# A change to a kernel

A Trainium2 kernel in Tile for eight cores. Each change is traced through the code before it is run; then its result is given, and at the end why.

## The inputs

From the reference program:

~~~python
D_MODEL = 1024
BATCH = 1
SEQ = 512
DEPTH = 2
HEAD_DIM = 64
A_Q_HEADS = 8
A_KV_HEADS = 2
A_GROUP = A_Q_HEADS // A_KV_HEADS
A_WINDOW = 128
A_BLOCK = 128
B_HEADS = 8
GRID_W = 64
NA_KH = 8
NA_KW = 16
RET_HEADS = 8
RET_DK = D_MODEL // RET_HEADS
RET_DV = 2 * D_MODEL // RET_HEADS
RET_CHUNK = 128
D_FF = 4 * D_MODEL
N_EVEN = (DEPTH + 1) // 2
N_ODD = DEPTH // 2
EVEN_SPLITS = (A_Q_HEADS * HEAD_DIM, A_KV_HEADS * HEAD_DIM, A_KV_HEADS * HEAD_DIM,
               B_HEADS * HEAD_DIM, B_HEADS * HEAD_DIM, B_HEADS * HEAD_DIM)
EVEN_IN = sum(EVEN_SPLITS)
EVEN_MIX = (A_Q_HEADS + B_HEADS) * HEAD_DIM
ODD_SPLITS = (RET_HEADS * RET_DK, RET_HEADS * RET_DK, RET_HEADS * RET_DV, RET_HEADS * RET_DV)
ODD_IN = sum(ODD_SPLITS)
ODD_MIX = RET_HEADS * RET_DV
RMS_EPS = 1e-6
GN_EPS = 1e-5
kernel_name = 'hybrid_swa_natten_retention_encoder'
_drawn_inputs = setup_float32
def setup_float32(seed: int = 0) -> dict:
    key = jax.random.key(0)
    ks = jax.random.split(key, 20)
    f32 = jnp.float32
    def nrm(k, shape, scale):
        return jax.random.normal(k, shape, f32) * scale
    def gain(k, shape):
        return 1.0 + 0.02 * jax.random.normal(k, shape, f32)
    hr = jnp.arange(RET_HEADS, dtype=f32)
    gamma = 1.0 - 2.0 ** (-5.0 - hr)
    base_logit = jnp.log(gamma) - jnp.log1p(-gamma)
    return {
        'x': nrm(ks[0], (BATCH, SEQ, D_MODEL), 1.0),
        'attn_norm_e': gain(ks[1], (N_EVEN, D_MODEL)),
        'w_in_e': nrm(ks[2], (N_EVEN, D_MODEL, EVEN_IN), D_MODEL ** -0.5),
        'q_norm_a': gain(ks[3], (N_EVEN, HEAD_DIM)),
        'k_norm_a': gain(ks[4], (N_EVEN, HEAD_DIM)),
        'sink_a': nrm(ks[5], (N_EVEN, A_Q_HEADS), 0.5),
        'q_norm_b': gain(ks[6], (N_EVEN, HEAD_DIM)),
        'k_norm_b': gain(ks[7], (N_EVEN, HEAD_DIM)),
        'rpb_b': nrm(ks[8], (N_EVEN, B_HEADS, 2 * NA_KH - 1, 2 * NA_KW - 1), 0.02),
        'w_out_e': nrm(ks[9], (N_EVEN, EVEN_MIX, D_MODEL), EVEN_MIX ** -0.5),
        'ret_norm_o': gain(ks[10], (N_ODD, D_MODEL)),
        'w_in_o': nrm(ks[11], (N_ODD, D_MODEL, ODD_IN), D_MODEL ** -0.5),
        'decay_fwd_o': base_logit[None] + nrm(ks[12], (N_ODD, RET_HEADS), 0.05),
        'decay_bwd_o': base_logit[None] + nrm(ks[13], (N_ODD, RET_HEADS), 0.05),
        'ret_gn_o': gain(ks[14], (N_ODD, ODD_MIX)),
        'w_out_o': nrm(ks[15], (N_ODD, ODD_MIX, D_MODEL), ODD_MIX ** -0.5),
        'mlp_norm': gain(ks[16], (DEPTH, D_MODEL)),
        'w_mlp_in': nrm(ks[17], (DEPTH, D_MODEL, D_FF), D_MODEL ** -0.5),
        'w_mlp_out': nrm(ks[18], (DEPTH, D_FF, D_MODEL), D_FF ** -0.5),
    }
def setup_float32(seed=0):
    import zlib
    import numpy as np
    out = dict(_drawn_inputs(seed))
    spreads = {}
    factors = {'attn_norm_e': 6.672,
     'q_norm_a': 8.0,
     'k_norm_a': 8.0,
     'sink_a': 8.0,
     'q_norm_b': 8.0,
     'k_norm_b': 8.0,
     'rpb_b': 8.0,
     'ret_norm_o': 3.334,
     'ret_gn_o': 22.415,
     'mlp_norm': 7.427}
    for name, (base, spread) in spreads.items():
        noise = np.random.default_rng([zlib.crc32(name.encode()), seed]).standard_normal(out[name].shape)
        drawn = base * np.exp(spread * noise) if base else spread * noise
        out[name] = __import__('jax').numpy.asarray(drawn.astype(out[name].dtype))
    for name, factor in factors.items():
        out[name] = (out[name] * factor).astype(out[name].dtype)
    return out
def setup_inputs():
    return {k: jnp.asarray(v).astype(jnp.bfloat16) for k, v in setup_float32(0).items()}
~~~

## The kernel

This version passes the check below.

~~~python
import math
import ml_dtypes
import numpy as np
import concourse.bass as bass
from concourse import mybir
BF = mybir.dt.bfloat16
FH = mybir.dt.float16
F32 = mybir.dt.float32
AF = mybir.ActivationFunctionType
OP = mybir.AluOpType
AX = mybir.AxisListType
GROUP = [list(range(8))]
NEG = -1e30
def input_shard_spec():
    c = ("core_a", "core_b", "hbm")
    return {
        "sink_a": (None, c),
        "rpb_b": (None, c, None, None),
        "decay_fwd_o": (None, c),
        "decay_bwd_o": (None, c),
        "ret_gn_o": (None, c),
        "w_mlp_in": (None, None, c),
        "w_mlp_out": (None, c, None),
        "w_out_o": (None, c, None),
    }
def _tables():
    p = np.arange(128)[:, None]
    rel = np.arange(384)[None, :] - 128 - p
    alibi = np.stack([np.where(np.abs(rel) <= 128, -(2.0 ** -(h + 1)) * np.abs(rel), NEG) for h in range(8)])
    cl = (127 - np.arange(128)) % 16
    masks = []
    for t, w0 in enumerate((0, 8, 24, 32)):
        c = 16 * t + cl
        cs = np.clip(c - 8, 0, 48)
        kc = w0 + np.arange(32)
        ok = (kc[None] >= cs[:, None]) & (kc[None] < cs[:, None] + 16)
        masks.append(np.broadcast_to(np.where(ok, 0.0, NEG)[:, None, :], (128, 8, 32)))
    masks = np.stack(masks, 1).reshape(128, 1024)
    return alibi.astype(ml_dtypes.bfloat16), masks.astype(ml_dtypes.bfloat16)
W0 = (0, 8, 24, 32)
WOFF = (16, 8, 8, 0)
def kernel(tc, ins, outs):
    nc = tc.nc
    alibi_np, masks_np = _tables()
    alibi_d = nc.inline_tensor(alibi_np, name="alibi_d")
    masks_d = nc.inline_tensor(masks_np, name="masks_d")
    rp_d = nc.dram_tensor("rp_scratch", [15, 16, 48], BF)
    x = ins["x"][0]
    out = outs[0][0]
    def after(dma, ins):
        info = mybir.DependencyInfo(mybir.DependencyClass.Sync, mybir.DependencyReason.DATA)
        tc.add_manual_dep(dma.ins, ins.ins.name, info, reason="pace the weight loads")
    sb = tc.sbuf_pool(name="sb", bufs=1)
    wk = tc.sbuf_pool(name="wk", bufs=2)
    pmm = tc.psum_pool(name="pmm", bufs=4)
    ptp = tc.psum_pool(name="ptp", bufs=2)
    pac = tc.psum_pool(name="pac", bufs=2)
    with sb as sb, wk as wk, pmm as pmm, ptp as ptp, pac as pac:
        T = lambda shape, dt, name: sb.tile(shape, dt, name=name)
        early_ctx = tc.sbuf_pool(name="early", bufs=1)
        early = early_ctx.__enter__()
        TE = lambda shape, dt, name: early.tile(shape, dt, name=name)
        mm = lambda: pmm.tile([128, 512], F32, name="mm")
        acc512 = lambda: pac.tile([128, 512], F32, name="ac")
        acc_tile = lambda: acc512()[:, 0:256].rearrange("p (k t) -> p k t", t=32)
        V, S, P, G = nc.vector, nc.scalar, nc.tensor, nc.gpsimd
        act = S.activation
        xs = TE([128, 4, 1024], BF, "xs")
        def load_x(n, eng):
            eng.dma_start(out=xs[:, n, :], in_=x[n * 128:(n + 1) * 128, :])
        load_x(0, nc.sync)
        load_x(2, nc.sync)
        gsA = T([8, 128], BF, "gsA")
        gsQ = T([2, 128], BF, "gsQ")
        gsB = T([26, 128], BF, "gsB")
        rps = T([15, 64], BF, "rps")
        scal = T([128, 3], BF, "scal")
        fold = lambda nm: ins[nm].rearrange("o (k p) -> (o k) p", p=128)
        V.memset(rps[:], 0.0)
        load_x(1, S)
        S.dma_start(out=gsA[:], in_=fold("attn_norm_e"))
        load_x(3, S)
        S.dma_start(out=rps[:, 16:47], in_=ins["rpb_b"][0, 0])
        S.preload_act_table_set("natural_log_exp_and_others")
        sq128 = lambda dt, nm: T([128, 128], dt, nm)
        ident, flip, blk, o1024, o256, identh = (sq128(FH if nm == "identh" else BF, nm)[:] for nm in ("ident", "flip", "blk", "o1024", "o256", "identh"))
        idi = TE([128, 2, 128], F32, "idi")
        G.iota(idi[:, 0], [[1, 128]], base=0, channel_multiplier=-1, allow_small_or_imprecise_dtypes=True)
        G.iota(idi[:, 1], [[1, 128]], base=-127, channel_multiplier=1, allow_small_or_imprecise_dtypes=True)
        pid = nc.sync.partition_id()
        for r0, a, b in ((0, "q_norm_a", "q_norm_b"), (1, "k_norm_a", "k_norm_b")):
            G.dma_start(out=gsQ[r0:r0 + 1, 0:64], in_=ins[a][:, :])
            G.dma_start(out=gsQ[r0:r0 + 1, 64:128], in_=ins[b][:, :])
        kA = TE([128, 512], FH, "kA")
        kB = TE([128, 512], FH, "kB")
        vA = TE([128, 4, 128], BF, "vA")
        vB = TE([128, 8, 128], BF, "vB")
        G.memset(kA[64:128, :], 0.0)
        G.memset(kB[0:64, :], 0.0)
        G.memset(vA[:, :, 64:128], 0.0)
        G.memset(vB[:, :, 0:64], 0.0)
        wrp = TE([128, 8, 48], BF, "wrp")
        base = rp_d[:, :, :]
        win = TE([128, 8, 384], BF, "win")
        w_in = ins["w_in_e"][0].rearrange("(k p) n -> p k n", p=128)
        kv = (pid >> 2) * 64
        def load_win(c):
            for i, off in list(enumerate((pid * 64, 768 + pid * 64, 512 + kv, 1280 + pid * 64, 640 + kv, 1792 + pid * 64)))[2 * c:2 * c + 2]:
                nc.sync.dma_start(out=win[:, :, i * 64:(i + 1) * 64], in_=w_in[:, :, bass.ds(off, 64)])
        load_win(0)
        rwin = bass.AP(rps[:].tensor, rps[:].offset, [rps[:].ap[0], [1, 16], [1, 48]])
        nc.sync.dma_start(out=rp_d[:, :, :], in_=rwin)
        load_win(1)
        load_win(2)
        ali = TE([128, 384], BF, "ali")
        nc.sync.dma_start(out=ali[:], in_=alibi_d[bass.ds(pid, 1), :, :].rearrange("o p n -> (o p) n"))
        nc.sync.dma_start(out=scal[:, 0:1], in_=ins["sink_a"][0:1, 0:1].partition_broadcast(128))
        msk = TE([128, 4, 8, 32], BF, "msk")
        nc.sync.dma_start(out=msk[:], in_=masks_d[:, :].rearrange("p (t r c) -> p t r c", t=4, r=8))
        src = bass.AP(base.tensor, 0, [[48, 128], [768, 8], [1, 48]])
        wrp_dma = nc.sync.dma_start(out=wrp[:], in_=src)
        xo = TE([64, 1024], BF, "xo")
        nc.sync.dma_start(out=xo[:], in_=x[bass.ds(pid * 64, 64), :])
        for i, nm in ((1, "decay_fwd_o"), (2, "decay_bwd_o")):
            nc.sync.dma_start(out=scal[:, i:i + 1], in_=ins[nm][0:1, 0:1].partition_broadcast(128))
        for r0, nr, nm in ((0, 8, "ret_norm_o"), (8, 16, "mlp_norm"), (24, 2, "ret_gn_o")):
            nc.sync.dma_start(out=gsB[r0:r0 + nr, :], in_=fold(nm))
        wo = T([128, 8, 1024], BF, "wo")
        w_oe = ins["w_out_e"][0].rearrange("(g r p) n -> g p r n", g=2, p=64)
        for g in range(2):
            dma = nc.sync.dma_start(out=wo[g * 64:(g + 1) * 64, :, :], in_=w_oe[g])
            after(dma, wrp_dma)
        w1, w2 = [None, None], [None, None]
        def load_mlp(l, w12):
            w1v = w12[:, 0:4, :].rearrange("p a (b n) -> p (a b) n", n=512)
            w2v = w12[:, 4:8, :]
            w1[l] = w1v
            w2[l] = w2v
            s1 = ins["w_mlp_in"][l].rearrange("(k p) n -> p k n", p=128)
            s2 = ins["w_mlp_out"][l].rearrange("(k p) n -> p k n", p=128)
            return [
                *(nc.sync.dma_start(out=w1v[:, 4 * i:4 * i + 4], in_=s1[:, 4 * i:4 * i + 4]) for i in range(2)),
                *(nc.sync.dma_start(out=w2v[:, 2 * i:2 * i + 2], in_=s2[:, 2 * i:2 * i + 2]) for i in range(2)),
            ]
        load_mlp(0, sb.tile([128, 8, 1024], BF, name="w12a", tag="w12a"))
        wio_b = T([128, 8, 768], BF, "wio")
        w_io = ins["w_in_o"][0].rearrange("(k p) n -> p k n", p=128)
        woo = T([128, 2, 1024], BF, "woo")
        def load_wio(c0, n, off):
            return nc.sync.dma_start(out=wio_b[:, :, c0:c0 + n], in_=w_io[:, :, bass.ds(off, n)])
        load_wio(0, 128, pid * 128)
        load_wio(128, 128, 1024 + pid * 128)
        load0 = [
            load_wio(256, 256, 2048 + pid * 256),
            load_wio(512, 256, 4096 + pid * 256),
            nc.sync.dma_start(out=woo[:], in_=ins["w_out_o"][0].rearrange("(c p) n -> p c n", p=128)),
        ]
        part = [T([128, 8, 8, 32], BF, f"part{h}") for h in range(2)]
        prec = [T([128, 8, 8, 32], BF, f"prec{h}") for h in range(2)]
        oa = [T([128, 8, 32], BF, f"oa{h}") for h in range(2)]
        orc = [T([128, 8, 32], BF, f"orc{h}") for h in range(2)]
        o2 = [T([128, 2, 256], BF, f"o2{h}") for h in range(2)]
        xg = [[T([128, 8, 32], FH if a == 1 else BF, f"xg{a}{h}") for h in range(2)] for a in range(2)]
        xga = [[T([128, 8, 8, 32], FH if a == 1 else BF, f"xga{a}{h}") for h in range(2)] for a in range(2)]
        fo = T([64, 1024], BF, "fo")
        class Ctx:
            pass
        C = Ctx()
        def open_cc(shared):
            C.ctx = tc.collective(replica_groups=GROUP, shared_outs=shared, sems=16)
            C.cc = C.ctx.__enter__()
            C.sems = list(C.cc.sems)
        def close_cc():
            C.ctx.__exit__(None, None, None)
        open_cc([s[:] for s in (*prec, *orc, *xga[0], *xga[1])])
        def a2a(dst, src, pat):
            s = C.sems.pop(0)
            inc = C.cc.remote_dma_broadcast_einops(dst, src, remote_sem=s, rearrange=pat)
            C.cc.wait_inc(s, inc, acquire=[dst])
        def gather(dst, src, pat):
            s = C.sems.pop(0)
            inc = C.cc.remote_dma_broadcast_einops(dst, src, remote_sem=s, repeat=pat)
            C.cc.wait_inc(s, inc, acquire=[dst])
        order_ctx = tc.manual_schedule(engines={mybir.EngineType.PE, mybir.EngineType.DVE, mybir.EngineType.Activation})
        order_ctx.__enter__()
        eps6 = T([128, 1], F32, "eps6")
        V.memset(eps6[:], 1e-6)
        V.tensor_scalar(ident, idi[:, 0], 0.0, None, op0=OP.is_equal)
        V.tensor_scalar(identh, idi[:, 0], 0.0, None, op0=OP.is_equal)
        V.tensor_scalar(flip, idi[:, 1], 0.0, None, op0=OP.is_equal)
        V.memset(o1024, 1.0 / 1024)
        V.memset(o256, 1.0 / 256)
        one = T([128, 128], BF, "one")[:]
        V.memset(one, 1.0)
        V.memset(blk, 0.0)
        for i in (0, 64):
            V.memset(blk[i:i + 64, i:i + 64], 1.0 / 64)
        eps5 = T([128, 1], F32, "eps5")
        V.memset(eps5[:], 1e-5)
        c80 = T([128, 1], F32, "c80")
        V.memset(c80[:], 80.0)
        lnk = T([128, 1], F32, "lnk")
        V.memset(lnk[:], -0.5 * math.log(128.0))
        gcA = T([128, 8], F32, "gcA")
        gcQ = T([128, 2], F32, "gcQ")
        gq = T([128, 1], F32, "gq")
        gk = gcQ[:, 1:2]
        gcol = T([128, 26], F32, "gcol")
        def gains(stage, n, dst, mul=1.0):
            gps = ptp.tile([128, 64], BF, name="tp")
            P.transpose(gps[:, 0:n], stage[:], ident[0:n, 0:n])
            V.tensor_scalar(dst[:], gps[:, 0:n], mul, None, op0=OP.mult)
        xT = TE([128, 8, 512], FH, "xT")
        ss = T([128, 4], F32, "ss")
        rs = T([128, 4], F32, "rs")
        E = T([128, 4], F32, "E")
        Eb = T([128, 4], BF, "Eb")
        El = T([128, 4], F32, "El")
        dE = TE([128, 2, 4, 128], BF, "dE")
        gA = gcA[:].unsqueeze(2).to_broadcast([128, 8, 128])
        def x_sq(n):
            junk = wk.tile([128, 1024], BF, name="junk", bufs=1)
            act(junk[:], xs[:, n, :], AF.Square, accum_out=ss[:, n:n + 1])
            G.tensor_scalar(E[:, n:n + 1], ss[:, n:n + 1], 1e-6 / 1024 / 256, 1e-12 / 256, op0=OP.mult, op1=OP.add)
            G.tensor_scalar(dE[:, 0, n, :], ident, E[:, n:n + 1], None, op0=OP.mult)
            G.tensor_copy(Eb[:, n:n + 1], E[:, n:n + 1])
            G.tensor_tensor(El[:, n:n + 1], E[:, n:n + 1], Eb[:, n:n + 1], OP.subtract)
            G.tensor_scalar(dE[:, 1, n, :], ident, El[:, n:n + 1], None, op0=OP.mult)
        def e_bcast(ps, n, stop):
            for i in range(2):
                P.matmul(ps, one, dE[:, i, n, :], start=i == 0, stop=stop and i == 1, skip_group_check=True)
        qT = TE([128, 512], FH, "qT")
        vT = TE([128, 512], BF, "vT")
        hs = lambda hh: slice(256 * hh, 256 * hh + 256)
        pq = [[mm()[:, 0:256] for _ in range(2)] for _ in range(2)]
        sqs, rqs = {}, {}
        def MM(b, hh):
            for k in range(8):
                P.matmul(pq[b][hh], win[:, k, b * 128:(b + 1) * 128], xT[:, k, hs(hh)], start=k == 0, stop=k == 7, skip_group_check=True)
        def SQ(b, hh):
            sqs[b, hh] = wk.tile([128, 256], BF, name="qsq")
            act(sqs[b, hh][:], pq[b][hh], AF.Square)
        def SS(b, hh):
            ms = ptp.tile([128, 256], F32, name="tp")
            for c in range(2):
                e_bcast(ms[:, 128 * c:128 * c + 128], 2 * hh + c, False)
            P.matmul(ms[:], blk, sqs[b, hh][:], start=False, stop=True, skip_group_check=True)
            rqs[b, hh] = (wk.tile([128, 256], F32, name="rq", bufs=4), ms)
        def LE(b, hh):
            rq, ms = rqs[b, hh]
            act(rq[:], ms[:], AF.Ln)
            act(rq[:], rq[:], AF.Exp, scale=-0.5)
        def F(hh, dst, b, r0, r1, g):
            V.scalar_tensor_tensor(dst[r0:r1, hs(hh)], pq[b][hh][r0:r1, :], g[r0:r1, :], rqs[b, hh][0][r0:r1, :], OP.mult, OP.mult)
        FQ = lambda hh: F(hh, qT, 0, 0, 128, gq)
        FA = lambda hh: F(hh, kA, 1, 0, 64, gk)
        FB = lambda hh: F(hh, kB, 1, 64, 128, gk)
        vps = acc512()
        def warm(n):
            ps = mm()[:, 0:128]
            for _ in range(n):
                P.matmul(ps, ident, flip, start=True, stop=True)
        sk, lam, l1 = (T([128, 2], F32, nm) for nm in ("sk", "lam", "l1"))
        nlb = T([128, 1], F32, "nlb")
        def decay1():
            V.tensor_copy(sk[:], scal[:, 1:3])
            V.scalar_tensor_tensor(l1[:], sk[:], -1.0, sk[:], OP.mult, OP.max)
            V.tensor_scalar(lam[:], sk[:], 0.0, None, op0=OP.min)
            act(l1[:], l1[:], AF.Exp, scale=-1.0)
            act(l1[:], l1[:], AF.Ln, bias=1.0)
        def decay2():
            V.tensor_tensor(lam[:], lam[:], l1[:], OP.subtract)
            V.tensor_scalar(nlb[:], lam[:, 1:2], -1.0, None, op0=OP.mult)
        def MV(hh, k0, k1):
            for k in range(k0, k1):
                P.matmul(vps[:, hs(hh)], win[:, k, 256:384], xT[:, k, hs(hh)], start=k == 0, stop=k == 7, skip_group_check=True)
        tps = {}
        def x_t(n):
            tp = tps[n] = ptp.tile([128, 8, 128], BF, name="tp")
            for k in range(8):
                P.transpose(tp[:, k, :], xs[:, n, k * 128:(k + 1) * 128], ident)
        def x_evac(n):
            xc = xT[:, :, n * 128:(n + 1) * 128]
            V.tensor_tensor(xc, tps[n][:], gA, OP.mult)
        rsb = TE([128, 512], F32, "rsb")
        def RSB():
            ps = acc512()
            for n in range(4):
                e_bcast(ps[:, 128 * n:128 * n + 128], n, True)
            act(rsb[:], ps[:], AF.Ln, scale=1e6)
            act(rsb[:], rsb[:], AF.Exp, scale=-0.5)
        gains(gsA, 8, gcA, 1.0 / 16)
        x_sq(0)
        x_sq(1)
        x_sq(2)
        x_sq(3)
        x_t(0)
        x_evac(0)
        x_t(1)
        x_evac(1)
        x_t(2)
        x_evac(2)
        x_t(3)
        x_evac(3)
        MM(0, 0)
        SQ(0, 0)
        MM(0, 1)
        gains(gsQ, 2, gcQ)
        V.tensor_scalar(gq[:], gcQ[:, 0:1], 0.125, None, op0=OP.mult)
        SS(0, 0)
        LE(0, 0)
        SQ(0, 1)
        MM(1, 0)
        FQ(0)
        SS(0, 1)
        SQ(1, 0)
        LE(0, 1)
        MM(1, 1)
        SS(1, 0)
        FQ(1)
        LE(1, 0)
        SQ(1, 1)
        FA(0)
        SS(1, 1)
        LE(1, 1)
        RSB()
        qB = TE([128, 4, 8, 16], FH, "qB")
        G.tensor_copy(qB[:], qT[:].rearrange("p (r t c) -> p t r c", t=4, c=16))
        kBr = kB[:].rearrange("p (r c) -> p r c", c=64)
        acc = [acc_tile() for _ in range(2)]
        started = [False, False]
        tiles = []
        for n in range(4):
            lo, hi = max(0, n - 1), min(4, n + 2)
            N = (hi - lo) * 128
            c0 = (lo - (n - 1)) * 128
            tiles.append(dict(A=True, n=n, lo=lo, N=N, q=qT[:, n * 128:(n + 1) * 128], k=kA[:, lo * 128:hi * 128], bias=[(ident, ali[:, c0:c0 + N])]))
        for t in range(4):
            G.tensor_tensor(msk[:, t], wrp[:, :, WOFF[t]:WOFF[t] + 32], msk[:, t], OP.add)
            bias = [(flip, msk[:, t].rearrange("p r c -> p (r c)"))]
            tiles.append(dict(A=False, t=t, N=256, q=qB[:, t].rearrange("p r c -> p (r c)"), k=kBr[:, :, W0[t]:W0[t] + 32], bias=bias))
        def scores(d):
            N = d["N"]
            n1 = N + 1 if d["A"] else N
            sc = d["sc"] = mm()[:, 0:n1]
            P.matmul(sc[:, 0:N], d["q"], d["k"], start=True, stop=False, skip_group_check=True)
            for perm, b in d["bias"]:
                P.matmul(sc[:, 0:N], perm, b, start=False, stop=False, skip_group_check=True)
            if d["A"]:
                P.matmul(sc[:, N:n1], ident, scal[:, 0:1], start=False, stop=True, skip_group_check=True)
        def soft(d):
            n1 = d["sc"].shape[-1]
            negm = wk.tile([128, 1], F32, name="negm")
            V.tensor_reduce(negm[:], d["sc"], AX.X, OP.max, negate=True)
            d["p"] = wk.tile([128, 400], FH, name="p", bufs=3)
            d["sm"] = wk.tile([128, 1], F32, name="sm")
            act(d["p"][:, 0:n1], d["sc"], AF.Exp, bias=negm[:], accum_out=d["sm"][:])
        def norm_t(d):
            ri = wk.tile([128, 1], F32, name="ri")
            V.reciprocal(ri[:], d["sm"][:])
            dg = wk.tile([128, 128], FH, name="dg")
            V.tensor_scalar(dg[:], identh, ri[:], None, op0=OP.mult)
            J = d["N"] // 128
            tp = d["tp"] = ptp.tile([128, 3, 128], F32, name="tp")
            for j in range(J):
                P.matmul(tp[:, j, :], d["p"][:, j * 128:(j + 1) * 128], dg[:], start=True, stop=True)
        def evac(d, i):
            J = d["N"] // 128
            tp = d["tp"]
            d["pT"] = wk.tile([128, 3, 128], FH, name="pT", bufs=3)
            act(d["pT"][:, 0:J, :], tp[:, 0:J, :], AF.Copy)
        def pv1(h, lhsT, rhs, outap):
            P.matmul(outap, lhsT, rhs, start=not started[h], stop=False, skip_group_check=True)
            started[h] = True
        def pv(d):
            pT = d["pT"]
            if d["A"]:
                n = d["n"]
                for j in range(d["N"] // 128):
                    for h in range(2):
                        pv1(h, vA[:, d["lo"] + j, :], pT[:, j, :].rearrange("p (r c) -> p r c", c=64)[:, :, h * 32:(h + 1) * 32], acc[h][:, 2 * n:2 * n + 2, :])
            else:
                t = d["t"]
                h = t // 2
                for j in range(2):
                    pv1(h, vB[:, t * 2 + j, :], pT[:, j, :], acc[h][:, :, 16 * (t % 2):16 * (t % 2) + 16])
                if t % 2 == 1:
                    V.tensor_copy(oa[h][:], acc[h][:])
                    a2a(orc[h][:], oa[h][:], "R p S f -> S p R f")
        vW = TE([128, 4, 8, 32], BF, "vW")
        di = T([128, 25, 32], F32, "di")
        def extra(i):
            if i == -2:
                MV(0, 0, 8)
            elif i == -1:
                MV(1, 0, 8)
            elif i == 0:
                V.tensor_tensor(vT[:], vps[:], rsb[:], OP.mult)
                vTr = vT[:].rearrange("p (r c) -> p r c", c=64)
                for t in range(4):
                    G.tensor_copy(vW[:, t], vTr[:, :, W0[t]:W0[t] + 32])
                for a in range(4):
                    G.iota(di[a * 32:(a + 1) * 32], [[32, 25], [1, 32]], base=-(64 * a + 288), channel_multiplier=-1, allow_small_or_imprecise_dtypes=True)
                tp = pmm.tile([128, 8, 128], BF, name="vtp", tag="mm")
                for n in range(4):
                    P.transpose(tp[:, n, :], vT[:, n * 128:(n + 1) * 128], ident)
                V.tensor_copy(vA[:, :, 0:64], tp[:, 0:4, 0:64])
            elif i == 2:
                tp = tpv[0] = pmm.tile([128, 8, 128], BF, name="vtp", tag="mm")
                for t in range(4):
                    for hf in range(2):
                        P.transpose(tp[:, t * 2 + hf, :], vW[:, t, 4 * hf:4 * hf + 4, :].rearrange("p r c -> p (r c)"), ident)
            elif i == 3:
                V.tensor_copy(vB[:, :, 64:128], tpv[0][:, :, 64:128])
            elif i == 6:
                gains(gsB, 26, gcol)
                xrp = ptp.tile([128, 8, 64], BF, name="tp")
                for k in range(8):
                    P.transpose(xrp[:, k, :], xo[:, k * 128:(k + 1) * 128], ident[0:64, 0:64])
                act(xr0[:], xrp[:], AF.Copy)
        tpv = [None]
        xr0 = T([128, 8, 64], BF, "xr0")
        for i in range(-2, 10):
            if i + 2 < 8:
                scores(tiles[i + 2])
            if i == -2:
                FA(1)
            if 0 <= i + 1 < 8:
                soft(tiles[i + 1])
            if i == -1:
                FB(1)
            extra(i)
            if i == -1:
                FB(0)
            if 0 <= i < 8:
                norm_t(tiles[i])
            if 0 <= i - 1 < 8:
                evac(tiles[i - 1], i - 1)
            if 0 <= i - 2 < 8:
                pv(tiles[i - 2])
            if i == 5:
                decay1()
        dmat = T([128, 25, 32], BF, "dmat")
        fl = lambda t: t[:].rearrange("p w c -> p (w c)")
        e1 = xs[:].rearrange("p n d -> p (n d)").bitcast(F32)[:, 0:800]
        decay2()
        V.tensor_scalar(e1, fl(di), nlb[:], None, op0=OP.mult)
        V.scalar_tensor_tensor(fl(di), fl(di), lam[:, 0:1], e1, OP.mult, OP.min)
        act(fl(dmat), fl(di), AF.Exp, bias=lnk[:])
        warm(10)
        early_ctx.__exit__(None, None, None)
        late_ctx = tc.sbuf_pool(name="late", bufs=1, reuse_waits="tile")
        late = late_ctx.__enter__()
        w12l = late.tile([128, 8, 1024], BF, name="w12l")
        load1 = load_mlp(1, w12l)
        prec2 = [late.tile([128, 8, 8, 32], BF, name=f"prec2{h}") for h in range(2)]
        xga2 = [late.tile([128, 8, 8, 32], BF, name=f"xga2{h}") for h in range(2)]
        def gb(c0, n=8):
            return gcol[:, c0:c0 + n].unsqueeze(2).to_broadcast([128, n, 32])
        def sqmm(sq):
            ms = ptp.tile([128, 32], F32, name="tp")
            for k in range(8):
                P.matmul(ms[:], o1024, sq[:, k, :], start=k == 0, stop=k == 7)
            ln = wk.tile([128, 32], F32, name="ln")
            act(ln[:], ms[:], AF.Ln, bias=eps6[:])
            return ln
        def rb(r, n=8):
            return r[:].unsqueeze(1).to_broadcast([128, n, 32])
        def r2_of(sq, nm):
            ln = sqmm(sq)
            r2 = T([128, 32], F32, nm)
            act(r2[:], ln[:], AF.Exp, scale=-1.0)
            return r2
        def square(src):
            sq = wk.tile([128, 8, 32], BF, name="osq")
            act(sq[:], src, AF.Square)
            return sq
        marks = {}
        def mlp_in(l, h, X, f, hb):
            ps = mm()[:, 0:256]
            for k in range(8):
                marks[l, h, f] = P.matmul(ps, w1[l][:, k, f * 128:(f + 1) * 128], X[:, :, k, :], start=k == 0, stop=k == 7)
            r = wk.tile([128, 256], F32, name="relu")
            act(r[:], ps, AF.Relu)
            V.tensor_tensor(hb[:, f, :], r[:], r[:], OP.mult)
        def put(h, m, ps, on_act=None):
            dst = part[h][:, :, m, :]
            src = ps.rearrange("p (s t) -> p s t", t=32)
            if m % 2 if on_act is None else on_act:
                act(dst, src, AF.Copy)
            else:
                V.tensor_copy(dst, src)
        def mlp_out(l, h, hb, m):
            ps = mm()[:, 0:256]
            for f in range(4):
                P.matmul(ps, w2[l][:, f, m * 128:(m + 1) * 128], hb[:, f, :], start=f == 0, stop=f == 3)
            put(h, m, ps)
        A2 = "R p S m t -> S p R m t"
        def send(h, m0, m1, pr):
            a2a(pr[h][:, :, m0:m1, :], part[h][:, :, m0:m1, :], A2)
        def part_sum(pr, m0, m1, ps, first=True):
            for r in range(8):
                P.matmul(ps[:, m0:m1, :].rearrange("p k t -> p (k t)"), ident, pr[:, r, m0:m1, :].rearrange("p k t -> p (k t)"), start=first and r == 0, stop=r == 7, skip_group_check=True)
        x1, r2a, x1sq = [None, None], [None, None], [None, None]
        for h in range(2):
            ps = acc_tile()
            P.matmul(ps[:], ident, xr0[:, :, h * 32:(h + 1) * 32], start=True, stop=False, skip_group_check=True)
            for m in range(8):
                for r in range(8):
                    P.matmul(ps[:, m, :], wo[:, r, m * 128:(m + 1) * 128], orc[h][:, r, :], start=False, stop=r == 7, skip_group_check=True)
            V.tensor_tensor(xg[0][h][:], ps, gb(8), OP.mult)
            gather(xga[0][h][:], xg[0][h][:], "R p k t -> S p R k t")
            x1[h] = T([128, 8, 32], F32, f"x1_{h}")
            sq = square(ps[:])
            act(x1[h][:], ps[:], AF.Copy)
            x1sq[h] = sq
        warm(8)
        x2 = [None, None]
        x2sq = [None, None]
        x2s = [None, None]
        def res_mlp(h, xin, r2, pr, nm, sqr):
            xo_ = T([128, 8, 32], F32, nm)
            t1 = wk.tile([128, 8, 32], F32, name="t1")
            sq = wk.tile([128, 8, 32], BF, name="osq")
            pss = [acc_tile() for _ in range(2)]
            for j in range(2):
                part_sum(pr[h], 4 * j, 4 * j + 4, pss[j])
            for j in range(2):
                js = slice(4 * j, 4 * j + 4)
                V.tensor_tensor(t1[:, js], pss[j][:, js], rb(r2, 4), OP.mult)
                V.tensor_tensor(xo_[:, js], t1[:, js], xin[:, js], OP.add)
                act(sq[:, js], xo_[:, js], AF.Square)
            return xo_, sq
        def odd_x2(h):
            x2[h], x2sq[h] = res_mlp(h, x1[h], r2a[h], prec, f"x2_{h}", True)
        def odd_send(h):
            ln = sqmm(x2sq[h])
            r1 = wk.tile([128, 32], F32, name="r1")
            act(r1[:], ln[:], AF.Exp, scale=-0.5)
            t2 = wk.tile([128, 8, 32], F32, name="t2")
            V.tensor_tensor(t2[:], x2[h][:], gb(0), OP.mult)
            V.tensor_tensor(xg[1][h][:], t2[:], rb(r1), OP.mult)
            xhi, xlo = (T([128, 8, 32], BF, f"x{nm}{h}") for nm in ("hi", "lo"))
            G.tensor_copy(xhi[:], x2[h][:])
            G.tensor_tensor(xlo[:], x2[h][:], xhi[:], OP.subtract)
            x2s[h] = (xhi, xlo)
            gather(xga[1][h][:], xg[1][h][:], "R p k t -> S p R k t")
        qo = T([128, 2, 256], BF, "qo")
        ko = T([128, 4, 128], BF, "ko")
        vo = T([128, 4, 256], BF, "vo")
        sg = T([128, 2, 2, 256], BF, "sg")
        Xc = [None, None]
        def odd_copy(h):
            Xc[h] = wk.tile([128, 8, 8, 32], FH, name="Xc", bufs=1)
            for j in range(2):
                rs_ = slice(4 * j, 4 * j + 4)
                V.tensor_copy(Xc[h][:, :, rs_], xga[1][h][:, rs_].rearrange("p r k t -> p k r t"))
        def odd_qk(h, bs=(0, 1)):
            X = xga[1][h]
            for b in bs:
                ps = mm()[:, 0:256]
                for k in range(8):
                    P.matmul(ps, wio_b[:, k, b * 128:(b + 1) * 128], X[:, :, k, :], start=k == 0, stop=k == 7)
                dst = qo[:, h, :] if b == 0 else ko[:, 2 * h:2 * h + 2, :].rearrange("p a t -> p (a t)")
                if (h, b) == (1, 1):
                    V.tensor_copy(dst, ps)
                else:
                    act(dst, ps, AF.Copy)
        def odd_v(h, js=(0, 1)):
            for j in js:
                ps = mm()[:, 0:256]
                for k in range(8):
                    P.matmul(ps, Xc[h][:, k, 4 * j:4 * j + 4, :].rearrange("p r t -> p (r t)"), wio_b[:, k, 256:512], start=k == 0, stop=k == 7)
                vj = wk.tile([128, 256], BF, name="vj")
                nm = wk.tile([128, 1], F32, name="nm")
                act(vj[:], ps, AF.Copy, scale=-1.0 / 256, accum_out=nm[:])
                V.tensor_scalar(vo[:, 2 * h + j, :], ps, nm[:], None, op0=OP.add)
        gps, sig = {}, {}
        def odd_g(h, bs):
            X = xga[1][h]
            if 0 in bs:
                gps[h] = mm()[:].rearrange("p (b t) -> p b t", b=2)
            for b in bs:
                for k in range(8):
                    P.matmul(gps[h][:, b, :], wio_b[:, k, 512 + b * 128:640 + b * 128], X[:, :, k, :], start=k == 0, stop=k == 7, skip_group_check=True)
        def silu(h, bs=slice(0, 2), steps=range(4)):
            if h not in sig:
                sig[h] = wk.tile([128, 2, 256], F32, name="sige")
            e = sig[h][:, bs]
            for s in steps:
                if s == 0:
                    act(e, gps[h][:, bs], AF.Relu, bias=c80[:])
                elif s == 1:
                    act(e, e, AF.Exp, scale=-1.0, bias=c80[:])
                elif s == 2:
                    act(e, e, AF.Ln, bias=1.0)
                else:
                    act(e, e, AF.Exp, scale=-1.0)
        def silu_gate(h, bs=(0, 1)):
            e = sig[h]
            for b in bs:
                V.scalar_tensor_tensor(sg[:, b, h, :], gps[h][:, b, :], gcol[:, 24 + b:25 + b], e[:, b, :], OP.mult, OP.mult)
        hbs = {}
        def hb_tile(l, h):
            hbs[l, h] = wk.tile([128, 4, 256], BF, name="hb")
            return hbs[l, h]
        hb = hb_tile(0, 0)
        for f in range(4):
            mlp_in(0, 0, xga[0][0], f, hb)
        for m in range(8):
            mlp_out(0, 0, hb, m)
            if m == 0:
                r2a[0] = r2_of(x1sq[0], "r2_00")
            if m == 1:
                r2a[1] = r2_of(x1sq[1], "r2_01")
            if m % 4 == 3:
                send(0, m - 3, m + 1, prec)
        hb = hb_tile(0, 1)
        for f in range(4):
            mlp_in(0, 1, xga[0][1], f, hb)
            if f == 2:
                odd_x2(0)
        for m in range(8):
            mlp_out(0, 1, hb, m)
            if m == 1:
                odd_send(0)
            if m % 4 == 3:
                send(1, m - 3, m + 1, prec)
        aTs = [wk.tile([128, 4, 256], BF, name="aT") for _ in range(2)]
        def ret_scores(h, kts):
            aT = aTs[h]
            for kt in kts:
                ps = mm()[:, 0:256]
                P.matmul(ps, ko[:, kt, :], qo[:, h, :], start=True, stop=True)
                w0 = h - kt // 2 - 8 * (kt % 2) + 9
                V.tensor_tensor(aT[:, kt, :].rearrange("p (r c) -> p r c", c=32), ps.rearrange("p (r c) -> p r c", c=32), dmat[:, w0:w0 + 15:2, :], OP.mult)
        odd_qk(0)
        odd_copy(0)
        odd_x2(1)
        odd_v(0, (0,))
        odd_send(1)
        odd_v(0, (1,))
        odd_g(0, (0, 1))
        ret_scores(0, (0, 1))
        silu(0)
        odd_copy(1)
        odd_qk(1, (1,))
        odd_v(1, (0,))
        ret_scores(0, (2, 3))
        silu_gate(0)
        odd_v(1, (1,))
        odd_qk(1, (0,))
        fr = sb.tile([64, 8, 1024], BF, name="fr", tag="w12a")
        close_cc()
        open_cc([*(s[:] for s in (*prec2, *prec, *xga2)), fr[:]])
        ysg, ysq, yps = {}, {}, {}
        def ret_pv(h):
            ps = mm()[:].rearrange("p (b t) -> p b t", b=2)
            for b in range(2):
                for kt in range(4):
                    P.matmul(ps[:, b, :], vo[:, kt, b * 128:(b + 1) * 128], aTs[h][:, kt, :], start=kt == 0, stop=kt == 3, skip_group_check=True)
            ysq[h] = wk.tile([128, 2, 256], BF, name="ysq")
            act(ysq[h][:], ps, AF.Square)
            yps[h] = ps
            if h == 0:
                ret_gate(h)
        def ret_gate(h):
            ysg[h] = wk.tile([128, 2, 256], BF, name="ysg")
            V.tensor_tensor(ysg[h][:], yps[h], sg[:, :, h, :], OP.mult)
        def ret_norm(h, then=None):
            ms = ptp.tile([128, 256], F32, name="tp")
            for b in range(2):
                P.matmul(ms[:], o256, ysq[h][:, b, :], start=b == 0, stop=b == 1)
            rt = wk.tile([128, 256], F32, name="rt")
            act(rt[:], ms[:], AF.Ln, bias=eps5[:])
            act(rt[:], rt[:], AF.Exp, scale=-0.5)
            if then:
                then()
            for b in range(2):
                V.tensor_tensor(o2[h][:, b, :], ysg[h][:, b, :], rt[:], OP.mult)
        def odd_out(h, also=None):
            for m in range(8):
                ps = mm()[:, 0:256]
                for b in range(2):
                    P.matmul(ps, woo[:, b, m * 128:(m + 1) * 128], o2[h][:, b, :], start=b == 0, stop=b == 1)
                put(h, m, ps, m % 2 == 1 if h else m % 4 == 3)
                if also:
                    also(m)
                if m % 4 == 3:
                    send(h, m - 3, m + 1, prec2)
        x3, r2b, x3sq = [None, None], [None, None], [None, None]
        x3ps = {}
        def odd_x3(h, *pieces):
            pss = x3ps.setdefault(h, {})
            for j in pieces:
                pss[j] = acc_tile()
                js = slice(4 * j, 4 * j + 4)
                for i, part2 in enumerate(x2s[h]):
                    P.matmul(pss[j][:, js].rearrange("p k t -> p (k t)"), ident, part2[:, js].rearrange("p k t -> p (k t)"), start=i == 0, stop=False, skip_group_check=True)
                part_sum(prec2[h], 4 * j, 4 * j + 4, pss[j], False)
                V.tensor_tensor(xg[0][h][:, js], pss[j][:, js], gb(16 + 4 * j, 4), OP.mult)
                gather(xga2[h][:, :, js], xg[0][h][:, js], "R p k t -> S p R k t")
        def x3_save(h):
            pss = x3ps[h]
            x3[h] = T([128, 8, 32], F32, f"x3_{h}")
            x3sq[h] = wk.tile([128, 8, 32], BF, name="osq")
            for j in range(2):
                js = slice(4 * j, 4 * j + 4)
                act(x3sq[h][:, js], pss[j][:, js], AF.Square)
                V.tensor_copy(x3[h][:, js], pss[j][:, js])
        def also(m):
            if m % 2 == 0:
                silu(1, steps=(m // 2,))
            if m == 3:
                ret_scores(1, (2, 3))
        ret_pv(0)
        ret_scores(1, (0, 1))
        ret_norm(0)
        odd_g(1, (0, 1))
        odd_out(0, also)
        ret_pv(1)
        silu_gate(1)
        odd_x3(0, 0)
        ret_gate(1)
        ret_norm(1, lambda: odd_x3(0, 1))
        x3_save(0)
        odd_out(1)
        def finish_sum(h, m0, m1):
            ps = acc_tile() if m0 < 6 else mm()[:, 0:256].rearrange("p (k t) -> p k t", t=32)
            part_sum(prec[h], m0, m1, ps)
            return ps
        def finish(h, m0, m1, ps):
            n = m1 - m0
            t1 = wk.tile([128, 6, 32], F32, name="t1f")
            V.tensor_tensor(t1[:, 0:n], ps[:, m0:m1], rb(r2b[h], n), OP.mult)
            xb = wk.tile([128, 6, 32], BF, name="xb")
            V.tensor_tensor(xb[:, 0:n], t1[:, 0:n], x3[h][:, m0:m1], OP.add)
            return xb
        def finish_t(h, m0, m1, xb):
            ho = slice(32 * h, 32 * h + 32)
            n = m1 - m0
            cs = slice(128 * m0, 128 * m1)
            tp = ptp.tile([32, 6, 128], BF, name="tp")
            for k in range(n):
                P.transpose(tp[:, k, :], xb[:, k, :], ident)
            V.tensor_copy(fo[ho, cs], tp[:, 0:n].rearrange("p k f -> p (k f)"))
            gather(fr[ho, :, cs], fo[ho, cs], "R p f -> S p R f")
            nc.sync.dma_start(out=out.rearrange("(r h p) d -> h p r d", h=2, p=32)[h][:, :, cs], in_=fr[ho, :, cs])
        hb = hb_tile(1, 0)
        for f in range(4):
            mlp_in(1, 0, xga2[0], f, hb)
            if f == 3:
                odd_x3(1, 0, 1)
                x3_save(1)
        for m in range(8):
            mlp_out(1, 0, hb, m)
            if m == 1:
                r2b[0] = r2_of(x3sq[0], "r2_10")
            if m == 5:
                r2b[1] = r2_of(x3sq[1], "r2_11")
            if m % 4 == 3:
                send(0, m - 3, m + 1, prec)
        hb = hb_tile(1, 1)
        for f in range(4):
            mlp_in(1, 1, xga2[1], f, hb)
            if f == 1:
                ps0 = finish_sum(0, 0, 4)
            if f == 2:
                ps1 = finish_sum(0, 4, 8)
                xb0 = finish(0, 0, 4, ps0)
            if f == 3:
                xb1 = finish(0, 4, 8, ps1)
                finish_t(0, 0, 4, xb0)
        for m in range(8):
            mlp_out(1, 1, hb, m)
            if m == 1:
                finish_t(0, 4, 8, xb1)
            if m in (5, 7):
                send(1, {5: 0, 7: 6}[m], m + 1, prec)
        ps0 = finish_sum(1, 0, 6)
        ps1 = finish_sum(1, 6, 8)
        finish_t(1, 0, 6, finish(1, 0, 6, ps0))
        finish_t(1, 6, 8, finish(1, 6, 8, ps1))
        close_cc()
        order_ctx.__exit__(None, None, None)
        late_ctx.__exit__(None, None, None)
        for dma, at in zip((*load0, *load1), ((0, 0, 0), (0, 0, 1), (0, 0, 2), (0, 1, 0), (0, 1, 1), (0, 1, 2), (0, 1, 3))):
            after(dma, marks[at])
~~~

## The check

Each version is built for the chip and then run in the instruction-level simulator with its race detector on. The run must end, and the outputs must be finite and agree with the reference within bounds. A version can fail by a data race, a semaphore race, a deadlock, NaN or inf, wrong values, a read of memory that it has not written, or a refusal by the build. The simulator fills memory that was never written with NaN and refuses most reads of bytes that still belong to an earlier tile. Tile gives a tile its slot at its first write; tiles of one tag take their slots in the order in which the code first writes them, while other ready work may be reordered; a deadlock over slots is found when the kernel is built. The race detector takes semaphore waits and drains, with what follows from them, as order. Queue order serves between TensorE's matmuls and transposes, except in the row-tile case below; on another engine it does not order a compute instruction's write after an earlier compute instruction's read, whatever the distance. It also counts as data races, when nothing orders them, two engines on one PSUM bank and 32-partition quadrant, reads included; two matmuls from different row tiles of one tiling mode into one bank and quadrant; and two Pool instructions in which different Q7 cores both read or both write the same 16 partitions, the cores being counted from each operand's start partition. A wait on an engine's compute instruction covers its earlier compute instructions. Most reads of SBUF or PSUM bytes last written under another tensor's name are refused, padding included.

## Change 1, to the kernel above

~~~diff
--- before.py
+++ after.py
@@ -70,6 +70,7 @@
             eng.dma_start(out=xs[:, n, :], in_=x[n * 128:(n + 1) * 128, :])
         load_x(0, nc.sync)
         load_x(2, nc.sync)
+        load_x(3, nc.sync)
         gsA = T([8, 128], BF, "gsA")
         gsQ = T([2, 128], BF, "gsQ")
         gsB = T([26, 128], BF, "gsB")
@@ -77,10 +78,8 @@
         scal = T([128, 3], BF, "scal")
         fold = lambda nm: ins[nm].rearrange("o (k p) -> (o k) p", p=128)
         V.memset(rps[:], 0.0)
+        S.dma_start(out=gsA[:], in_=fold("attn_norm_e"))
         load_x(1, S)
-        S.dma_start(out=gsA[:], in_=fold("attn_norm_e"))
-        load_x(3, S)
-        S.dma_start(out=rps[:, 16:47], in_=ins["rpb_b"][0, 0])
         S.preload_act_table_set("natural_log_exp_and_others")
         sq128 = lambda dt, nm: T([128, 128], dt, nm)
         ident, flip, blk, o1024, o256, identh = (sq128(FH if nm == "identh" else BF, nm)[:] for nm in ("ident", "flip", "blk", "o1024", "o256", "identh"))
@@ -88,6 +87,7 @@
         G.iota(idi[:, 0], [[1, 128]], base=0, channel_multiplier=-1, allow_small_or_imprecise_dtypes=True)
         G.iota(idi[:, 1], [[1, 128]], base=-127, channel_multiplier=1, allow_small_or_imprecise_dtypes=True)
         pid = nc.sync.partition_id()
+        G.dma_start(out=rps[:, 16:47], in_=ins["rpb_b"][0, 0])
         for r0, a, b in ((0, "q_norm_a", "q_norm_b"), (1, "k_norm_a", "k_norm_b")):
             G.dma_start(out=gsQ[r0:r0 + 1, 0:64], in_=ins[a][:, :])
             G.dma_start(out=gsQ[r0:r0 + 1, 64:128], in_=ins[b][:, :])
@@ -221,11 +221,14 @@
         def x_sq(n):
             junk = wk.tile([128, 1024], BF, name="junk", bufs=1)
             act(junk[:], xs[:, n, :], AF.Square, accum_out=ss[:, n:n + 1])
-            G.tensor_scalar(E[:, n:n + 1], ss[:, n:n + 1], 1e-6 / 1024 / 256, 1e-12 / 256, op0=OP.mult, op1=OP.add)
-            G.tensor_scalar(dE[:, 0, n, :], ident, E[:, n:n + 1], None, op0=OP.mult)
-            G.tensor_copy(Eb[:, n:n + 1], E[:, n:n + 1])
-            G.tensor_tensor(El[:, n:n + 1], E[:, n:n + 1], Eb[:, n:n + 1], OP.subtract)
-            G.tensor_scalar(dE[:, 1, n, :], ident, El[:, n:n + 1], None, op0=OP.mult)
+        def x_eps(hh):
+            ns = slice(2 * hh, 2 * hh + 2)
+            V.tensor_scalar(E[:, ns], ss[:, ns], 1e-6 / 1024 / 256, 1e-12 / 256, op0=OP.mult, op1=OP.add)
+            V.tensor_copy(Eb[:, ns], E[:, ns])
+            V.tensor_tensor(El[:, ns], E[:, ns], Eb[:, ns], OP.subtract)
+            for n in (2 * hh, 2 * hh + 1):
+                V.tensor_scalar(dE[:, 0, n, :], ident, E[:, n:n + 1], None, op0=OP.mult)
+                V.tensor_scalar(dE[:, 1, n, :], ident, El[:, n:n + 1], None, op0=OP.mult)
         def e_bcast(ps, n, stop):
             for i in range(2):
                 P.matmul(ps, one, dE[:, i, n, :], start=i == 0, stop=stop and i == 1, skip_group_check=True)
@@ -256,8 +259,8 @@
         FA = lambda hh: F(hh, kA, 1, 0, 64, gk)
         FB = lambda hh: F(hh, kB, 1, 64, 128, gk)
         vps = acc512()
-        def warm(n):
-            ps = mm()[:, 0:128]
+        def warm(n, ps=None):
+            ps = mm()[:, 0:128] if ps is None else ps[:, 0:128]
             for _ in range(n):
                 P.matmul(ps, ident, flip, start=True, stop=True)
         sk, lam, l1 = (T([128, 2], F32, nm) for nm in ("sk", "lam", "l1"))
@@ -289,19 +292,26 @@
                 e_bcast(ps[:, 128 * n:128 * n + 128], n, True)
             act(rsb[:], ps[:], AF.Ln, scale=1e6)
             act(rsb[:], rsb[:], AF.Exp, scale=-0.5)
+        x_t(0)
         gains(gsA, 8, gcA, 1.0 / 16)
         x_sq(0)
         x_sq(1)
         x_sq(2)
         x_sq(3)
-        x_t(0)
+        wps = acc512()
+        warm(2, wps)
         x_evac(0)
         x_t(1)
+        warm(2, wps)
         x_evac(1)
         x_t(2)
+        warm(2, wps)
+        x_eps(0)
         x_evac(2)
         x_t(3)
+        warm(4, wps)
         x_evac(3)
+        x_eps(1)
         MM(0, 0)
         SQ(0, 0)
         MM(0, 1)
@@ -420,11 +430,13 @@
                 act(xr0[:], xrp[:], AF.Copy)
         tpv = [None]
         xr0 = T([128, 8, 64], BF, "xr0")
-        for i in range(-2, 10):
-            if i + 2 < 8:
-                scores(tiles[i + 2])
-            if i == -2:
+        for i in range(-3, 10):
+            if i == -3:
+                scores(tiles[0])
                 FA(1)
+                continue
+            if i + 3 < 8:
+                scores(tiles[i + 3])
             if 0 <= i + 1 < 8:
                 soft(tiles[i + 1])
             if i == -1:
~~~

### Trace

1. The diff, in order.
 - Hunks 1 to 3: `load_x(3, nc.sync)` moves to the sync queue. `gsA` is loaded before `load_x(1, S)`. The load of `rps[:, 16:47]` moves from the scalar queue to `G.dma_start`, after `pid`.
 - Hunk 4: the `E`, `Eb`, `El`, `dE` work leaves `x_sq` and Pool, and becomes `x_eps(hh)` on Vector, two columns at a time.
 - Hunk 5: `warm` takes an optional `ps`.
 - Hunk 6: `x_t(0)` goes before `gains(gsA...)`. A new `wps = acc512()` in `pac` (tag "ac", 2 slots) takes four groups of warm matmuls. `x_eps(0)` and `x_eps(1)` are placed among the evacuations.
 - Hunk 7: the attention loop starts at -3, with scores three tiles ahead in `pmm` (tag "mm", 4 slots).

2. The input loads. `xs[:, 3, :]` is [128, 1024] bf16 from rows 384:512, as before, with a plain copy that the sync queue may issue. All four chunks still have exactly one load: 0, 2, 3 on sync and 1 on scalar. `gsA` still has its one load before `gains(gsA, 8, gcA, 1.0 / 16)`.

3. Can `rps` be copied to DRAM before its bias values land? The sequence is `V.memset(rps[:], 0.0)`, then `G.dma_start(out=rps[:, 16:47], in_=ins["rpb_b"][0, 0])`, then, after `load_win(0)`, `nc.sync.dma_start(out=rp_d[:, :, :], in_=rwin)`. The Pool load is still traced after the memset and before the reader, so write-after-write and read-after-write are both derived in the same direction. The width is 47-16 = 31 = 2*16-1, on 15 partitions, bf16 to bf16. A plain DMA from the Pool queue is legal. `rwin` reads `rps` through the same tensor as before. It closes on those two lines.

4. `x_eps` operands. For hh=0, `ns` = 0:2; for hh=1, 2:4. `V.tensor_scalar(E[:, ns], ss[:, ns], ...)` reads fp32 [128,2] in SBUF. `Eb` is a bf16 copy, and `El` subtracts bf16 from fp32 with both inputs starting at partition 0, so the quadrant hazard of the Trainium skill's Vector page does not arise. Then `dE[:, 0, n, :]` uses `E[:, n:n + 1]`, an fp32 [128,1] pointer, and `dE[:, 1, n, :]` uses `El`. Both are legal on Vector.

5. Does Vector code now consume its own small results unsafely? The skill's Vector page says that the drain does not protect a same-engine pointer scalar read. Here `E` and `El` are exactly such scalars. The operands are all pool tiles named directly, so the framework's dependency tracking inserts the waits; manual scheduling fixes order and does not remove semaphores. No race follows.

6. Who writes `ss`, and who reads `dE`? `x_sq(0)` to `x_sq(3)` are traced first, each writing `ss[:, n:n + 1]` through `accum_out`. `x_eps(0)` follows after warm group three and reads columns 0 and 1. `x_eps(1)` follows `x_evac(3)` and reads 2 and 3. The first reader is `SS(0, 0)`, using n=0,1; `SS(0, 1)` uses 2,3; `RSB` uses all. All come later. The arithmetic is the same: about 4e-9 for `E`, split into high and low bf16 parts. Values are retained.

7. Does Vector in fixed order block anyone in a circle? Vector: gains scalar, evac 0, evac 1, `x_eps(0)`, evac 2, evac 3, `x_eps(1)`. `x_eps(0)` waits on scalar squares, which wait only on the `xs` DMAs and on one-slot `junk`, whose accesses are all on the scalar engine. Nothing there waits on Vector beyond earlier setup. No cycle.

8. Tag "tp", two slots. First writes: tps0 (a), the gains tile (b), tps1, tps2, tps3. tps1 needs the gains tile freed by `V.tensor_scalar(dst[:]...)`, which is before `x_evac(0)` on Vector. tps2 needs `x_evac(0)`, tps3 needs `x_evac(1)`. `x_eps(0)` sits after `x_evac(1)`, so tps3 does not even depend on it. `x_t(0)` needs only `ident` and `xs[:, 0]`; `ident` is written by Vector earlier.

9. Tag "ac", two slots. `vps = acc512()` is called early but is first written at `MV(0, 0, 8)`. First writes are: `wps`, the RSB tile, `vps`, acc[0], acc[1]. `wps` takes slot a and frees after `warm(4, wps)`, since nothing reads it. RSB takes b. `vps` takes a. acc[0] needs b, freed by `act(rsb[:], ps[:], AF.Ln, scale=1e6)`. acc[1] needs a, freed by `V.tensor_tensor(vT[:], vps[:], rsb[:], OP.mult)` at i=0. The first `pv` is at i=2. No slot is wanted before a release that depends on it.

10. Does reusing the warm bank disturb sums? `MV` starts each half with `start=k == 0`, which clears the bank's bits; half 0 is finished before half 1 starts. All 512 columns of `vps` are written before the read. The warm matmuls read `ident` and `flip`, both Vector-written earlier. `wps[:, 0:128]` is 512 bytes in one bank.

11. Loop coverage. i=-3: `scores(tiles[0])`, `FA(1)`, `continue`. i=-2: scores 1, `extra(-2)`. i=-1: scores 2, soft 0, FB(1), `extra(-1)`, FB(0). i=4: scores 7. i=5: none. Each tile is scored once. `FA(1)` runs once.

12. Are the keys ready? Tile 0 reads `kA[:, 0:256]`, written by `FA(0)`. Tile 1 reads `kA[:, 0:384]`, after `FA(1)` at i=-3. Tile 2 at i=-1 reads 128:512, covered. Tile 4, the first reader of `kB`, is now at i=1, after both FB calls at i=-1. `qB` and `msk[:, 0]` are written by Pool code traced before the loop.

13. Tag "mm", four slots: the main suspicion. Slots a,b,c,d hold pq00, pq01, pq10, pq11. sc0 takes a (after `FQ(0)`), sc1 takes b (after `FQ(1)`). At i=-1, sc2 is written while pq10 and pq11 still await FB(0) and FB(1), which are traced later. Is that a deadlock? Vector reaches them through soft 0's reduce, which needs only sc0; FB needs `rqs[1, 0]` and `rqs[1, 1]`, finished by `LE`. Neither needs TensorE work after sc2, such as `MV(1, 0, 8)`. So TensorE waits on Vector and Vector never waits back.

14. Continuing by hand. i=0: sc3 follows, with sc1 and sc2 live; `vtp` makes four live at most, as sc0 was freed by soft 0's exp. i=1: sc4, after sc1 (soft 1) and `vtp` (copy to `vA`) are released. i=2: sc5 with sc3, sc4 live; soft 3 follows, then the second `vtp` makes at most four. i=3: sc6 needs one slot while sc4, sc5 and `vtp` are live; sc3 was freed by soft 3 at i=2, before anything that waits on sc6. `vtp` is freed at `extra(3)`. i=4: sc7 takes sc4's slot, freed by soft 4 at i=3. Strict rotation gives the same feasible outcome: sc6 takes the first `vtp`'s slot, sc7 takes sc4's.

15. SBUF pools of the loop: `p` (3 slots), `negm`, `sm`, `ri`, `dg`, `pT` keep their distances, because `soft`, `norm_t`, `evac` and `pv` keep their indices. Only PSUM lookahead grows.

16. Weighing. No fault remains. The riskiest new access is the write of sc2 into a slot still held by a `pq[1]` tile, closed by `FB(1)` and `FB(0)` depending on nothing later than sc2. Second is the Pool-issued load of `rps`, ordered by its place before `rwin`. The forecast is that the version passes.

Verdict before the run: it passes the check (chance of passing: 90 in 100).

### Result

The version passed the check.

## Why change 1 passed

A near version read memory that it had not written, or went out of bounds:

~~~text
concourse.bass_interp.WorkerFailure: Worker process crashed during simulation: 1 (exit code 1), 2 (exit code 1), 3 (exit code 1), 4 (exit code 1), 5 (exit code 1), 6 (exit code 1), 7 (exit code 1), 8 (exit code 1)
Worker 1 raised RuntimeError: Attempt to read data for sbuf tensor kA_141 (id: 19) accessed memory that's partially uninitialized
(The other workers' errors are in this exception's `raised`, and on stderr.)
~~~

From that version to this one:

~~~diff
--- before.py
+++ after.py
@@ -434,9 +434,8 @@
             if i == -3:
                 scores(tiles[0])
+                FA(1)
                 continue
             if i + 3 < 8:
                 scores(tiles[i + 3])
-            if i == -2:
-                FA(1)
             if 0 <= i + 1 < 8:
                 soft(tiles[i + 1])
~~~

The change scores one tile further ahead, so each key write must also come before its earlier reader. Tile 1 has `lo=0, hi=3` and reads `kA[:, 0:384]`. `FA(0)` fills columns 0:256 of rows 0:64, and `FA(1)` fills 256:512. Rows 64:128 are filled by `G.memset(kA[64:128, :], 0.0)`. Scoring tile 1 at i=-2 therefore needs `FA(1)` traced earlier, and the passing version runs it at i=-3, right after `scores(tiles[0])`, which needs only columns 0:256.

The near version left `if i == -2: FA(1)` below `scores(tiles[i + 3])`. There tile 1's matmul was traced before the write of columns 256:384 in rows 0:64. Dependencies follow trace order, so the later write cannot feed the earlier read. The message says a read of `kA_141` met "partially uninitialized" memory. It does not name the instruction, but only the four `A` tiles' score matmuls read `kA`, and of these only tile 1's is traced before `FA(1)` while reading columns that `FA(1)` writes: tile 0 stops at column 256, and tiles 2 and 3 are scored later. That the simulator refuses such a read comes from the message; that it needed this write comes from the code.

The other early reads hold: tile 2 reads 128:512 after `FA(1)`, and tile 4, first reader of `kB`, is scored at i=1, after `FB(1)` and `FB(0)` at i=-1.

The trace in hindsight. Step 12 decided it: it gives tile 1's range 0:384 and closes it with `FA(1)` at i=-3, which is what the near version lacked. Step 16 ranked the slot wait of sc2 above this read, although the near run shows the key order to be the tight place. Its "slot still held by a `pq[1]` tile" rests on a guess at slot choice: sc0, sc1 and both `pq[1]` tiles fill the four "mm" slots, and sc0's could be freed first by soft 0's exp. Either way Vector waits on nothing after sc2. Step 5 rests on automatic semaphores. The pass settles the slot doubts of steps 8, 9, 13 and 14 at build and the race doubts of steps 3 and 5 in the simulator; the chip is not run.

To carry over. When a software-pipelined loop issues its matmuls one iteration earlier, list each tile's exact column range and check that every piecewise write of those columns is traced before the new position of the read.
